# A change to a kernel

A Trainium2 kernel in raw Bass. Each change is traced through the code before it is run; then its result is given, and at the end why.

## The inputs

From the reference program:

~~~python
D_MODEL = 1024
BATCH = 1
SEQ = 2048
DEPTH = 1
DEC_BATCH = 1
DEC_SEQ = 512
PAST_LEN = 128
N_MIXERS = 4
D_FF = 4 * D_MODEL
EPS = 1e-6
POOL_WINDOWS = (2, 4, 8, 16)
N_POOL_GROUPS = len(POOL_WINDOWS)
POOL_GROUP = D_MODEL // N_POOL_GROUPS
CONV_WIDTH = 31
SGU_WIDTH = D_MODEL
SGU_HEADS = 4
SGU_HEAD_DIM = SGU_WIDTH // SGU_HEADS
SGU_CHUNK = 128
FNET_GROUPS = 4
FNET_GROUP = D_MODEL // FNET_GROUPS
N_POOL_LAYERS = (DEPTH - 0 + N_MIXERS - 1) // N_MIXERS
N_CONV_LAYERS = (DEPTH - 1 + N_MIXERS - 1) // N_MIXERS
N_SGU_LAYERS = (DEPTH - 2 + N_MIXERS - 1) // N_MIXERS
N_FNET_LAYERS = (DEPTH - 3 + N_MIXERS - 1) // N_MIXERS
kernel_name = "interleaved_pool_conv_sgu_fourier_encoder"
_drawn_inputs = setup_inputs
def setup_inputs(seed: int = 0) -> dict:
    key = jax.random.key(seed)
    ks = jax.random.split(key, 32)
    D = D_MODEL
    def nrm(k, shape, scale):
        return jax.random.normal(k, shape, jnp.float32) * scale
    def gain(k, shape):
        return 1.0 + 0.05 * jax.random.normal(k, shape, jnp.float32)
    return {
        "x_prompt": nrm(ks[0], (BATCH, SEQ, D), 1.0),
        "x_sample": nrm(ks[1], (DEC_BATCH, DEC_SEQ, D), 1.0),
        "norm_mix_g": gain(ks[2], (DEPTH, D)),
        "norm_mlp_g": gain(ks[3], (DEPTH, D)),
        "w_up": nrm(ks[4], (DEPTH, D, D_FF), D ** -0.5),
        "w_down": nrm(ks[5], (DEPTH, D_FF, D), D_FF ** -0.5),
        "final_norm_g": gain(ks[6], (D,)),
        "pool_w": nrm(ks[7], (N_POOL_LAYERS, N_POOL_GROUPS, POOL_GROUP, POOL_GROUP), POOL_GROUP ** -0.5),
        "pool_scale": gain(ks[8], (N_POOL_LAYERS, D)),
        "conv_w_in": nrm(ks[9], (N_CONV_LAYERS, D, 2 * D), D ** -0.5),
        "conv_b_in": nrm(ks[10], (N_CONV_LAYERS, 2 * D), 0.02),
        "conv_dw": nrm(ks[11], (N_CONV_LAYERS, CONV_WIDTH, D), CONV_WIDTH ** -0.5),
        "conv_dw_b": nrm(ks[12], (N_CONV_LAYERS, D), 0.02),
        "conv_ln_g": gain(ks[13], (N_CONV_LAYERS, D)),
        "conv_ln_b": nrm(ks[14], (N_CONV_LAYERS, D), 0.02),
        "conv_w_out": nrm(ks[15], (N_CONV_LAYERS, D, D), D ** -0.5),
        "conv_b_out": nrm(ks[16], (N_CONV_LAYERS, D), 0.02),
        "sgu_w_in": nrm(ks[17], (N_SGU_LAYERS, D, 2 * SGU_WIDTH), D ** -0.5),
        "sgu_b_in": nrm(ks[18], (N_SGU_LAYERS, 2 * SGU_WIDTH), 0.02),
        "sgu_ln_g": gain(ks[19], (N_SGU_LAYERS, SGU_WIDTH)),
        "sgu_ln_b": nrm(ks[20], (N_SGU_LAYERS, SGU_WIDTH), 0.02),
        "sgu_ws": nrm(ks[21], (N_SGU_LAYERS, SGU_HEADS, SGU_CHUNK, SGU_CHUNK), SGU_CHUNK ** -0.5),
        "sgu_bs": gain(ks[22], (N_SGU_LAYERS, SGU_HEADS, SGU_CHUNK)),
        "sgu_w_out": nrm(ks[23], (N_SGU_LAYERS, SGU_WIDTH, D), SGU_WIDTH ** -0.5),
        "sgu_b_out": nrm(ks[24], (N_SGU_LAYERS, D), 0.02),
        "fnet_w_out": nrm(ks[25], (N_FNET_LAYERS, D, D), D ** -0.5),
        "fnet_b_out": nrm(ks[26], (N_FNET_LAYERS, D), 0.02),
    }
def setup_inputs(seed=0):
    import zlib
    import numpy as np
    out = dict(_drawn_inputs(seed))
    spreads = {}
    factors = {}
    for name, (base, spread) in spreads.items():
        noise = np.random.default_rng([zlib.crc32(name.encode()), seed]).standard_normal(out[name].shape)
        drawn = base * np.exp(spread * noise) if base else spread * noise
        out[name] = __import__('jax').numpy.asarray(drawn.astype(out[name].dtype))
    for name, factor in factors.items():
        out[name] = (out[name] * factor).astype(out[name].dtype)
    return out
~~~

## The kernel

This version passes the check below. Parts that the changes do not touch are left out, as marked.

~~~python
from contextlib import ExitStack
import concourse.bass as bass
from concourse import mybir
from concourse.alu_op_type import AluOpType as ALU
P = 128
D = 1024
F = 4096
GT = 512
GROUPS = 5
EPS = 1e-6
WINDOWS = 4
WC = D // WINDOWS
CT = WC // P
HALO = 8
HT = GT + 2 * HALO
NORMS = GT // P + 1
FC = 256
CHUNKS = F // FC
FT = FC // P
DT = D // P
TT = GT // P
HALF = 512
NH = D // HALF
OUTS = TT * NH
RING = 4
MIX_PAIRS = WINDOWS
PAIRS = CHUNKS // 2
PAIR_OUTS = 2 * OUTS
MIX_PAIR_OUTS = PAIR_OUTS + TT
GROUP_OUTS = PAIRS * PAIR_OUTS + WINDOWS * TT
# ... lines 31 to 44 stand in the diff
        def sb(name, shape, dt=f32):
            return ctx.enter_context(nc.sbuf_tensor(name, shape, dt))
        def pb(name, shape):
# ... lines 48 to 61 stand in the diff
        a_lo = sb("a_lo", [P, 2, FT, GT], f32r)
        wd_last_hi = h2_hi[:, 0:FT * NH, :]
        wd_last_lo = h2_lo[:, 0:FT * NH, :]
        acc = sb("acc", [P, TT, D])
        xr = sb("xr", [P, TT, D])
        xh = sb("xh", [2 * HALO, D])
        xw = sb("xw", [P, NORMS, WC])
        ht = sb("ht", [P, CT, HT])
        sums = [sb(f"sums{i}", [P, CT, HT]) for i in range(2)]
        end_scale = sb("end_scale", [P, WINDOWS, CT, 2, HALO])
        dt_hi = sb("dt_hi", [P, CT, GT], f32r)
        dt_lo = sb("dt_lo", [P, CT, GT], f32r)
        junk = dt_hi[:, :, :].rearrange("p c t -> p (c t)")
        x1 = sb("x1", [P, TT, D])
        pw_hi = sb("pw_hi", [P, WINDOWS * CT, WC], f32r)
        pw_lo = sb("pw_lo", [P, WINDOWS * CT, WC], f32r)
        g_fin_b = sb("g_fin_b", [P, D])
        g_mix_c = sb("g_mix_c", [P, DT])
        g_mlp_c = sb("g_mlp_c", [P, DT])
        ident = sb("ident", [P, P])
        power = sb("power", [P, NORMS])
        eps = sb("eps", [P, NORMS])
        ms_x = sb("ms_x", [P, NORMS])
        me_x = sb("me_x", [P, NORMS])
        rs_x = sb("rs_x", [P, NORMS])
        ms_m = sb("ms_m", [P, TT])
        me_m = sb("me_m", [P, TT])
        rs_m = sb("rs_m", [P, TT])
        ms_f = sb("ms_f", [P, TT])
        me_f = sb("me_f", [P, TT])
# ... lines 92 to 100 stand in the diff
        const_set = sem("const_set")
# ... lines 102 to 108 stand in the diff
        wd_hi_done = sem("wd_hi_done")
        wd_lo_done = sem("wd_lo_done")
        up_done = sem("up_done")
        relu_done = sem("relu_done")
        square_done = sem("square_done")
        a_hi_done = sem("a_hi_done")
        a_lo_done = sem("a_lo_done")
        ring_full = sem("ring_full")
        ring_read = sem("ring_read")
# ... lines 118 to 123 stand in the diff
        xw_done = sem("xw_done")
        x_turned = sem("x_turned")
        ht_done = sem("ht_done")
        summed = sem("summed")
        diff_done = sem("diff_done")
        dt_hi_done = sem("dt_hi_done")
        dt_lo_done = sem("dt_lo_done")
        ms_m_done = sem("ms_m_done")
        me_m_done = sem("me_m_done")
        rs_m_done = sem("rs_m_done")
        x1n_done = sem("x1n_done")
# ... lines 135 to 140 left out
        final_done = sem("final_done")
        block = ctx.enter_context(nc.Block())
        def ring_base(g):
# ... lines 144 to 179 stand in the diff
            def load_halos(m):
                sp.dma_start(xh[:, :], halos[m]).then_inc(halo_in, 16)
            def load_ends(m):
                sp.dma_start(end_scale[:, :, :, :, :], ends[m]).then_inc(ends_in, 16)
            def store(g):
                for j in range(TT):
                    sp.wait_ge(final_done, TT * g + j + 1)
                    sp.dma_start(out[g, j * P:(j + 1) * P, :], acc[:, j, :]).then_inc(acc_moved, 16)
# ... lines 188 to 217 stand in the diff
                    step(n0 + CHUNKS - 1, CHUNKS - 1, 0)
# ... lines 219 to 230 stand in the diff
            group(GROUPS - 2, True, False)
            group(GROUPS - 1, False, False)
# ... lines 233 to 259 stand in the diff
                    if j > 0:
                        act.wait_ge(ms_x_done, NORMS * m + j)
                    rows, src = (P, xr[:, j, :]) if j < TT else (2 * HALO, xh[:, :])
                    mean_square(src, ms_x[0:rows, j:j + 1], rows).then_inc(ms_x_done, 1)
            def norm_rows(m, w):
                act.wait_ge(rs_x_done, m + 1)
                for j in range(NORMS):
# ... lines 267 to 275 stand in the diff
                    act.wait_ge(x_turned, TURNS * v + c + 1)
                    nc.scalar.copy(ht[:, c, HALO:HALO + GT], mix_ps[:, c, :]).then_inc(ht_done, 1)
                act.wait_ge(x_turned, TURNS * v + TURNS)
                both = ht[:, :, :].rearrange("p c (a b) -> p c a b", b=HALO)[:, :, 0:HT // HALO:HT // HALO - 1, :]
                src = mix_ps[:, 0, 0:CT * P].rearrange("p (c a b) -> p c a b", c=CT, b=HALO)[:, :, 0:2, :]
                nc.scalar.copy(both, src).then_inc(ht_done, 1)
            def split_pooled(m, w):
                act.wait_ge(diff_done, WINDOWS * m + w + 1)
                nc.scalar.copy(dt_hi[:, :, :], sums[w % 2][:, :, HALO:HALO + GT]).then_inc(dt_hi_done, 1)
            def mixed_stats(m, outs):
                act.wait_ge(ring_read, outs)
                for j in range(TT):
                    if j > 0:
                        act.wait_ge(ms_m_done, TT * m + j)
                    mean_square(x1[:, j, :], ms_m[:, j:j + 1]).then_inc(ms_m_done, 1)
            def norm_mixed(m):
                act.wait_ge(rs_m_done, m + 1)
                for j in range(TT):
                    nc.scalar.activation(xr[:, j, :], x1[:, j, :], ACT.Copy,
                                         scale=rs_m[:, j:j + 1]).then_inc(x1n_done, 1)
            def split_h2(m, d):
                act.wait_ge(transposed, DT * m + d + 1)
                nc.scalar.activation(h2_hi[:, d, :], mix_ps[:, d % 2, :], ACT.Copy,
                                     scale=g_mlp_c[:, d:d + 1]).then_inc(h2_hi_done, 1)
            def final_stats(g, outs_before):
                for j in range(TT):
                    act.wait_ge(ring_read, outs_before + NH * (j + 1))
# ... lines 303 to 357 stand in the diff
                outs = ring_base(g)
                for w in range(MIX_PAIRS):
# ... lines 360 to 386 stand in the diff
            with act.Fori(0, PAIRS - 1) as i:
# ... lines 388 to 395 stand in the diff
                nc.scalar.copy(wd_last_hi[:, NH * t:NH * (t + 1), :],
                               wd_raw[:, t, :].rearrange("p (h e) -> p h e", h=NH)).then_inc(wd_hi_done, 1)
# ... lines 398 to 407 stand in the diff
                    dve.wait_ge(wd_hi_done, FT * n + t + 1)
                    nc.vector.tensor_tensor(wd_lo[:, t, :], wd_raw[:, t, :], wd_hi[:, t, :].bitcast(f32),
                                            ALU.subtract).then_inc(wd_lo_done, 1)
# ... lines 411 to 420 left out
            def add_pooled(m, w, outs):
                for j in range(TT):
                    c = ds(w * WC, WC)
                    dve.wait_ge(ring_full, outs + j + 1)
# ... lines 425 to 431 stand in the diff
            def split_pooled(m, w):
                dve.wait_ge(dt_hi_done, WINDOWS * m + w + 1)
                nc.vector.tensor_tensor(dt_lo[:, :, :], sums[w % 2][:, :, HALO:HALO + GT],
                                        dt_hi[:, :, :].bitcast(f32), ALU.subtract).then_inc(dt_lo_done, 1)
            def split_h2(m, d):
                dve.wait_ge(h2_hi_done, DT * m + d + 1)
                nc.vector.scalar_tensor_tensor(h2_lo[:, d, :], mix_ps[:, d % 2, :], g_mlp_c[:, d:d + 1],
                                               h2_hi[:, d, :].bitcast(f32),
                                               ALU.mult, ALU.subtract).then_inc(h2_lo_done, 1)
            def finish(g, j):
                dve.wait_ge(rs_f_done, TT * g + j + 1)
                nc.vector.scalar_tensor_tensor(acc[:, j, :], acc[:, j, :], rs_f[:, j:j + 1], g_fin_b[:, :],
                                               ALU.mult, ALU.mult).then_inc(final_done, 1)
# ... lines 445 to 475 stand in the diff
            split_wu(1, 1)
            def step(n, slot, outs, after={}, first_of=None):
# ... lines 478 to 489 stand in the diff
                step(n, 0, outs, first_of=first_of)
                step(n + 1, 1, outs + OUTS)
            def mix_pair(g, w):
# ... lines 493 to 498 left out
            with dve.Fori(0, GROUPS - 1) as g:
# ... lines 500 to 504 left out
                    pair(n0 + 2 * i + 1, outs + WINDOWS * TT + i * PAIR_OUTS)
                n = n0 + CHUNKS - 1
                last = outs + GROUP_OUTS - PAIR_OUTS
# ... lines 508 to 521 stand in the diff
            g = GROUPS - 1
            n0 = CHUNKS * g
            pair(n0 + 1, LAST_BASE, first_of=g)
# ... lines 525 to 547 left out
        def _(pool):
# ... lines 549 to 564 left out
                rms(ms_m[:, :], me_m[:, :], rs_m[:, :], TT, me_m_done, m + 1, rs_m_done)
            def final_rms(g):
                for j in range(TT):
# ... lines 568 to 575 stand in the diff
                n0 = CHUNKS * g
# ... lines 577 to 583 stand in the diff
                with pool.Fori(2 * MIX_PAIRS + 1, CHUNKS) as i:
                    squares(n0 + i + 1)
                final_rms(g)
            n0 = CHUNKS * (GROUPS - 1)
            with pool.Fori(1, CHUNKS) as i:
                squares(n0 + i)
            final_rms(GROUPS - 1)
# ... lines 591 to 605 stand in the diff
                    pe.wait_ge(relu_done, FT * (n - 1) + t + 1)
                    up_tile(n, t)
# ... lines 608 to 624 left out
            def down(n, slot, outs, final=False, after={}):
                down_ready(n)
                for o in range(OUTS):
                    down_out(slot, outs, o, final)
                    for work in after.get(o, []):
# ... lines 630 to 636 stand in the diff
                                                   xw[:, j, c * P:(c + 1) * P], ident[:, :])
                    last.then_inc(x_turned, 1)
            def turn_halos(m, w):
                pe.wait_ge(ht_done, TURNS * (WINDOWS * m + w) + 1)
                for c in range(CT):
# ... lines 642 to 649 stand in the diff
                        pe.wait_ge(ring_read, outs + j + 1 - RING)
# ... lines 651 to 659 stand in the diff
                    pe.wait_ge(ht_done, TURNS * WINDOWS * (m + 1))
                else:
                    pe.wait_ge(h2_lo_done, DT * m + d - 1)
                for j in range(TT):
                    last = nc.tensor.transpose(mix_ps[:, d % 2, j * P:(j + 1) * P],
# ... lines 665 to 686 stand in the diff
            with pe.Fori(0, GROUPS - 1) as g:
                n0 = CHUNKS * g
                outs = ring_base(g)
# ... lines 690 to 706 left out
                    down(n, 1, outs_i + OUTS)
                n = n0 + CHUNKS - 1
# ... lines 709 to 721 stand in the diff
            n0 = CHUNKS * (GROUPS - 1)
            with pe.Fori(0, PAIRS - 1) as i:
# ... lines 724 to 736 left out
    scale = np.ones((GROUPS, WINDOWS, 2, HALO), np.float32)
# ... lines 738 to 744 left out
    scale = np.broadcast_to(scale[:, None, :, None], (GROUPS, P, WINDOWS, CT, 2, HALO))
    return np.ascontiguousarray(scale)
def kernel(x_prompt, x_sample, norm_mix_g, norm_mlp_g, w_up, w_down, final_norm_g, pool_w, pool_scale, **unused):
# ... lines 748 to 752 left out
    for seq in seqs:
        edge = np.zeros((HALO, D), np.float32)
        rows = np.concatenate([edge, seq, edge])
        for at in range(0, len(seq), GT):
            halos.append(np.concatenate([rows[at:at + HALO], rows[at + HALO + GT:at + HT]]))
# ... lines 758 to 765 stand in the diff
        "g_mlp": np.ascontiguousarray(np.asarray(norm_mlp_g)[0].reshape(DT, P).T),
        "g_fin": np.ascontiguousarray(np.asarray(final_norm_g)),
# ... lines 768 to 778 left out
~~~

## The check

Each version is built for the chip and then run in the instruction-level simulator with its race detector on. The run must end, and the outputs must be finite and agree with the reference within bounds. A version can fail by a data race, a semaphore race, a deadlock, NaN or inf, wrong values, a read of memory that it has not written, or a refusal by the build. The simulator fills memory that was never written with NaN and refuses most reads of bytes that still belong to an earlier tile.

## Change 1, to the kernel above

~~~diff
--- before.py
+++ after.py
@@ -31,14 +31,16 @@
 ACC_LOADS = 2 * 16
 FIRST_OUTS = WINDOWS * TT
 TURNS = CT + 1
+TURN_ORDER = (3, 2, 1, 0)
+POOL_ORDER = (3, 1, 0, 2)
+ACT_ROWS = (0, 1)
+DVE_ROWS = (2, 3)
 SUM_STEPS = [sum(v + 2 for v in range(w)) for w in range(WINDOWS + 1)]
 def build(nc, x, halos, w_up, w_down, pool_w, pool_scale, g_mix, g_mlp, g_fin, ends, ident_in, out):
     f32 = mybir.dt.float32
     f32r = mybir.dt.float32r
     ACT = mybir.ActivationFunctionType
     ds = bass.ds
-    w_up_v = w_up.rearrange("(t p) f -> p t f", p=P)
-    w_down_v = w_down.rearrange("(t p) d -> p t d", p=P)
     pool_w_v = pool_w.rearrange("g (t p) e -> p (g t) e", p=P)
     ctx = ExitStack()
     with ctx:
@@ -48,14 +50,20 @@
             return ctx.enter_context(nc.psum_tensor(name, shape, f32))
         def sem(name):
             return ctx.enter_context(nc.semaphore(name))
+        with ExitStack() as rooms:
+            def room(name, shape):
+                return rooms.enter_context(nc.sbuf_tensor(name, shape, f32))
+            first_rows = room("first_rows", [P, TT, D])
+            first_ht = [room(f"first_ht{w}", [P, CT, HT]) for w in range(WINDOWS - 1)]
+            first_sums = [[room(f"first_sums{w}{i}", [P, CT, HT]) for i in range(2)] for w in (1, 2)]
         h2_hi = sb("h2_hi", [P, DT, GT], f32r)
         h2_lo = sb("h2_lo", [P, DT, GT], f32r)
-        wu_raw = sb("wu_raw", [P, DT, FC])
-        wu_hi = sb("wu_hi", [P, DT, FC], f32r)
-        wu_lo = sb("wu_lo", [P, DT, FC], f32r)
-        wd_raw = sb("wd_raw", [P, FT, D])
         wd_hi = sb("wd_hi", [P, FT, D], f32r)
         wd_lo = sb("wd_lo", [P, FT, D], f32r)
+        wu_raw = sb("wu_raw", [P, FT, DT, P])
+        wu_hi = sb("wu_hi", [P, FT, DT, P], f32r)
+        wu_lo = sb("wu_lo", [P, FT, DT, P], f32r)
+        wd_raw = sb("wd_raw", [P, FT, D])
         relu = sb("relu", [P, FT, GT])
         square = sb("square", [P, FT, GT])
         a_hi = sb("a_hi", [P, 2, FT, GT], f32r)
@@ -92,9 +100,17 @@
         rs_f = sb("rs_f", [P, TT])
         pw_raw = acc[:, 0:2, :].rearrange("p a (b e) -> p (a b) e", e=WC)
         scale_b = acc[:, 2, :]
+        first_halos = relu[0:2 * HALO, :, :].rearrange("p c t -> p (c t)")
+        first_ht = first_ht + [ht]
+        first_room = [sums, *first_sums, sums]
+        first_dt = [(dt_hi[:, :, :], dt_lo[:, :, :]), (h2_hi[:, 0:CT, :], h2_hi[:, CT:2 * CT, :])]
         up_ps = pb("up_ps", [P, FT, HALF])
         ring_ps = pb("ring_ps", [P, RING, HALF])
         mix_ps = pb("mix_ps", [P, 2, HALF])
+        first_banks = [(mix_ps[:, 0, :], mix_ps[:, 1, :]), (ring_ps[:, 0, :], ring_ps[:, 1, :]),
+                       (ring_ps[:, 2, :], ring_ps[:, 3, :]), (up_ps[:, 1, :], mix_ps[:, 0, :])]
+        first_halo_bank = up_ps[:, 0, 0:WINDOWS * CT * 2 * HALO].rearrange(
+            "p (w c t) -> p w c t", w=WINDOWS, c=CT)
         acc_moved = sem("acc_moved")
         g_mix_in = sem("g_mix_in")
         gain_in = sem("gain_in")
@@ -102,7 +118,7 @@
         pool_scaled = sem("pool_scaled")
         pool_hi = sem("pool_hi")
         pool_lo = sem("pool_lo")
-        wu_in = sem("wu_in")
+        wu_in = [sem(f"wu_in{t}") for t in range(FT)]
         wu_hi_done = sem("wu_hi_done")
         wu_lo_done = sem("wu_lo_done")
         wd_in = sem("wd_in")
@@ -118,6 +134,9 @@
         xr_in = [sem(f"xr_in{j}") for j in range(TT)]
         halo_in = sem("halo_in")
         ends_in = sem("ends_in")
+        first_normed = [sem(f"first_normed{h}") for h in range(NH)]
+        first_summed = [sem(f"first_summed{w}") for w in range(WINDOWS)]
+        first_x1n = [sem(f"first_x1n{h}") for h in range(NH)]
         ms_x_done = sem("ms_x_done")
         me_x_done = sem("me_x_done")
         rs_x_done = sem("rs_x_done")
@@ -144,36 +163,42 @@
             return FIRST_OUTS + g * GROUP_OUTS
         LAST_BASE = ring_base(GROUPS - 1)
         MIX_END = MIX_PAIRS * MIX_PAIR_OUTS
-        def window_sums(engine, eng, m, w):
-            eng.wait_ge(ends_in, 16 * (m + 1))
-            eng.wait_ge(ht_done, TURNS * (WINDOWS * m + w + 1))
-            done = SUM_STEPS[WINDOWS] * m + SUM_STEPS[w]
+        def window_sums(engine, eng, w, ht, room, done_sem, done):
             src = ht
             for level in range(w + 1):
                 shift = 2 ** level
                 last = level == w
                 first = HALO - 2 ** w
                 n = GT + 2 ** (w + 1) - 2 * shift
-                dst, to = sums[level % 2], (2 ** w if last else 0)
+                dst, to = room[level % 2], (2 ** w if last else 0)
                 engine.tensor_tensor(dst[:, :, first + to:first + to + n], src[:, :, first:first + n],
-                                     src[:, :, first + shift:first + shift + n], ALU.add).then_inc(summed, 1)
+                                     src[:, :, first + shift:first + shift + n], ALU.add).then_inc(done_sem, 1)
                 done = done + 1
-                eng.wait_ge(summed, done)
+                eng.wait_ge(done_sem, done)
                 src = dst
             ends_of = src[:, :, HALO:HALO + GT].rearrange("p c (a b) -> p c a b", b=HALO)
             both = ends_of[:, :, 0:GT // HALO:GT // HALO - 1, :]
-            engine.tensor_tensor(both, both, end_scale[:, w, :, :, :], ALU.mult).then_inc(summed, 1)
+            engine.tensor_tensor(both, both, end_scale[:, w, :, :, :], ALU.mult).then_inc(done_sem, 1)
+        def sum_first(engine, eng, w):
+            eng.wait_ge(ends_in, 16)
+            eng.wait_ge(ht_done, TURNS * (TURN_ORDER.index(w) + 1))
+            window_sums(engine, eng, w, first_ht[w], first_room[w], first_summed[w], 0)
+        def pooled(w):
+            return first_room[w][w % 2][:, :, HALO:HALO + GT]
         @block.sync
         def _(sp):
-            def load_wu(n, k):
-                sp.dma_start(wu_raw[:, :, :], w_up_v[:, :, ds(k * FC, FC)]).then_inc(wu_in, 16)
-            def load_wd(n, k):
-                sp.dma_start(wd_raw[:, :, :], w_down_v[:, ds(k * FT, FT), :]).then_inc(wd_in, 16)
+            def load_wu(k, t):
+                sp.dma_start(wu_raw[:, t, :, :], w_up[k, t]).then_inc(wu_in[t], 16)
+            def next_wu(n, k):
+                for t in range(FT):
+                    sp.wait_ge(wu_lo_done, FT * (n - 1) + t + 1)
+                    load_wu(k, t)
+            def load_wd(k):
+                sp.dma_start(wd_raw[:, :, :], w_down[k]).then_inc(wd_in, 16)
             def step(n, k, k_next):
-                sp.wait_ge(wu_lo_done, 2 * n + 2)
-                load_wu(n + 1, k_next)
-                sp.wait_ge(wd_lo_done, 2 * n)
-                load_wd(n, k)
+                next_wu(n + 1, k_next)
+                sp.wait_ge(wd_lo_done, FT * n)
+                load_wd(k)
             def load_rows(m):
                 for j in range(TT):
                     sp.dma_start(xr[:, j, :], x[m, j * P:(j + 1) * P, :]).then_inc(xr_in[j], 16)
@@ -188,30 +213,35 @@
             def prefetch_rows(m):
                 sp.wait_ge(transposed, DT * m)
                 load_rows(m)
-                sp.wait_ge(xw_done, NORMS * WINDOWS * m)
+                sp.wait_ge(xw_done, NORMS * WINDOWS * (m - 1))
                 load_halos(m)
-                sp.wait_ge(summed, SUM_STEPS[WINDOWS] * m)
+                sp.wait_ge(summed, SUM_STEPS[WINDOWS] * (m - 1))
                 load_ends(m)
             load_rows(0)
             load_halos(0)
+            sp.dma_start(g_mix_c[:, :], g_mix).then_inc(g_mix_in, 16)
+            sp.dma_start(scale_b, pool_scale.partition_broadcast(P)).then_inc(acc_moved, 16)
+            sp.dma_start(pw_raw, pool_w_v).then_inc(acc_moved, 16)
+            sp.dma_start(ident[:, :], ident_in).then_inc(gain_in, 16)
             load_ends(0)
-            sp.dma_start(pw_raw, pool_w_v).then_inc(acc_moved, 16)
-            sp.dma_start(scale_b, pool_scale.partition_broadcast(P)).then_inc(acc_moved, 16)
-            sp.dma_start(g_mix_c[:, :], g_mix).then_inc(g_mix_in, 16)
             sp.dma_start(g_mlp_c[:, :], g_mlp).then_inc(gain_in, 16)
-            sp.dma_start(ident[:, :], ident_in).then_inc(gain_in, 16)
             sp.dma_start(g_fin_b[:, :], g_fin.partition_broadcast(P)).then_inc(gain_in, 16)
-            load_wu(0, 0)
-            load_wd(0, 0)
-            sp.wait_ge(wu_lo_done, 2)
-            load_wu(1, 1)
-            prefetch_rows(1)
-            sp.wait_ge(wu_lo_done, 4)
-            load_wu(2, 2)
+            for t in range(FT):
+                load_wu(0, t)
+            load_wd(0)
+            next_wu(1, 1)
+            sp.wait_ge(transposed, DT)
+            load_rows(1)
+            sp.wait_ge(first_normed[0], NORMS)
+            load_halos(1)
+            for w in range(WINDOWS):
+                sp.wait_ge(first_summed[w], w + 2)
+            load_ends(1)
+            next_wu(2, 2)
             def group(g, mixer, prefetch):
                 n0 = CHUNKS * g
                 sp.wait_ge(wd_lo_done, 2 * (n0 + 1))
-                load_wd(n0 + 1, 1)
+                load_wd(1)
                 with sp.Fori(2, CHUNKS - 1) as k:
                     step(n0 + k, k, k + 1)
                 if mixer:
@@ -219,12 +249,11 @@
                     step(n0 + CHUNKS, 0, 1)
                 else:
                     sp.wait_ge(wd_lo_done, 2 * (n0 + CHUNKS - 1))
-                    load_wd(n0 + CHUNKS - 1, CHUNKS - 1)
+                    load_wd(CHUNKS - 1)
                 if prefetch:
                     prefetch_rows(g + 2)
                 if mixer:
-                    sp.wait_ge(wu_lo_done, 2 * (n0 + CHUNKS + 2))
-                    load_wu(n0 + CHUNKS + 2, 2)
+                    next_wu(n0 + CHUNKS + 2, 2)
                 store(g)
             with sp.Fori(0, GROUPS - 2) as g:
                 group(g, True, True)
@@ -233,27 +262,29 @@
             sp.wait_ge(acc_moved, ACC_LOADS + 16 * TT * GROUPS)
         @block.scalar
         def _(act):
-            def split_wu(n):
-                for h in range(2):
-                    act.wait_ge(wu_in, 16 * (n + 1))
-                    act.wait_ge(up_done, FT * n)
-                    s = slice(h * DT // 2, (h + 1) * DT // 2)
-                    nc.scalar.copy(wu_hi[:, s, :], wu_raw[:, s, :]).then_inc(wu_hi_done, 1)
+            def split_wu(n, t, first=False):
+                act.wait_ge(wu_in[t], 16 * (n + 1))
+                if not first:
+                    act.wait_ge(up_done, FT * (n - 1) + t + 1)
+                nc.scalar.copy(wu_hi[:, t, :, :], wu_raw[:, t, :, :]).then_inc(wu_hi_done, 1)
             def split_wd(n, outs_before):
                 for t in range(FT):
                     act.wait_ge(wd_in, 16 * (n + 1))
                     act.wait_ge(ring_full, outs_before)
                     nc.scalar.copy(wd_hi[:, t, :], wd_raw[:, t, :]).then_inc(wd_hi_done, 1)
-            def activate(n, slot, first=False):
+            def activate(n, slot, t, first=False):
+                act.wait_ge(up_done, FT * n + t + 1)
+                if not first:
+                    act.wait_ge(square_done, FT * (n - 1) + t + 1)
+                nc.scalar.activation(relu[:, t, :], up_ps[:, t, :], ACT.Relu).then_inc(relu_done, 1)
+                act.wait_ge(relu_done, FT * n + t + 1)
+                nc.scalar.activation(a_hi[:, slot, t, :], relu[:, t, :], ACT.Square).then_inc(a_hi_done, 1)
+            def follow_up(n, slot, first=False):
                 for t in range(FT):
-                    act.wait_ge(up_done, FT * n + t + 1)
-                    if not first:
-                        act.wait_ge(square_done, FT * (n - 1) + t + 1)
-                    nc.scalar.activation(relu[:, t, :], up_ps[:, t, :], ACT.Relu).then_inc(relu_done, 1)
-                    act.wait_ge(relu_done, FT * n + t + 1)
-                    nc.scalar.activation(a_hi[:, slot, t, :], relu[:, t, :], ACT.Square).then_inc(a_hi_done, 1)
-            def mean_square(src, dst, rows=P):
-                return nc.scalar.activation(junk[0:rows, :], src, ACT.Square, scale=D ** -0.5, accum_out=dst)
+                    activate(n, slot, t, first)
+                    split_wu(n + 1, t)
+            def mean_square(src, dst, rows=P, squares=junk):
+                return nc.scalar.activation(squares[0:rows, :], src, ACT.Square, scale=D ** -0.5, accum_out=dst)
             def row_stats(m):
                 for j in range(NORMS):
                     act.wait_ge(xr_in[j] if j < TT else halo_in, 16 * (m + 1))
@@ -267,9 +298,6 @@
                     rows, src = (P, xr[:, j, ds(w * WC, WC)]) if j < TT else (2 * HALO, xh[:, ds(w * WC, WC)])
                     nc.scalar.activation(xw[0:rows, j, :], src, ACT.Copy,
                                          scale=rs_x[0:rows, j:j + 1]).then_inc(xw_done, 1)
-            def next_norm_rows(m, w):
-                act.wait_ge(x_turned, TURNS * (WINDOWS * m + w))
-                norm_rows(m, w)
             def keep_turned(m, w):
                 v = WINDOWS * m + w
                 for c in range(CT):
@@ -303,55 +331,79 @@
                     if j > 0:
                         act.wait_ge(ms_f_done, TT * g + j)
                     mean_square(acc[:, j, :], ms_f[:, j:j + 1]).then_inc(ms_f_done, 1)
-            act.wait_ge(const_set, 4)
-            row_stats(0)
-            norm_rows(0, 0)
-            for w in range(WINDOWS):
-                if w > 0:
-                    act.wait_ge(diff_done, w)
-                keep_turned(0, w)
-                if w + 1 < WINDOWS:
-                    next_norm_rows(0, w + 1)
-                if w == 0:
-                    for q in range(2):
-                        act.wait_ge(pool_scaled, 4 * q + 4)
-                        nc.scalar.copy(pw_hi[:, 4 * q:4 * q + 4, :],
-                                       pw_raw[:, 4 * q:4 * q + 4, :]).then_inc(pool_hi, 1)
-                else:
-                    act.wait_ge(ring_full, TT * w)
-                split_pooled(0, w)
-            for h in range(2):
-                act.wait_ge(wu_in, 16)
-                nc.scalar.copy(wu_hi[:, h * DT // 2:(h + 1) * DT // 2, :],
-                               wu_raw[:, h * DT // 2:(h + 1) * DT // 2, :]).then_inc(wu_hi_done, 1)
-            mixed_stats(0, FIRST_OUTS)
-            norm_mixed(0)
+            act.wait_ge(const_set, 3)
+            for j in ACT_ROWS:
+                act.wait_ge(xr_in[j], 16)
+                mean_square(xr[:, j, :], ms_x[:, j:j + 1], squares=first_rows[:, j, :]).then_inc(ms_x_done, 1)
+            act.wait_ge(halo_in, 16)
+            mean_square(xh[:, :], ms_x[0:2 * HALO, TT:TT + 1], 2 * HALO).then_inc(ms_x_done, 1)
+            def first_norm(h):
+                c = slice(h * HALF, (h + 1) * HALF)
+                act.wait_ge(rs_x_done, 1)
+                for j in ACT_ROWS:
+                    nc.scalar.activation(first_rows[:, j, c], xr[:, j, c], ACT.Copy,
+                                         scale=rs_x[:, j:j + 1]).then_inc(first_normed[h], 1)
+                nc.scalar.activation(first_halos[:, c], xh[:, c], ACT.Copy,
+                                     scale=rs_x[0:2 * HALO, TT:TT + 1]).then_inc(first_normed[h], 1)
+            def first_keep(i):
+                to = first_ht[TURN_ORDER[i]]
+                for c in range(CT):
+                    act.wait_ge(x_turned, TURNS * i + c + 1)
+                    nc.scalar.copy(to[:, c, HALO:HALO + GT], first_banks[i][c]).then_inc(ht_done, 1)
+                act.wait_ge(x_turned, TURNS * i + TURNS)
+                both = to[:, :, :].rearrange("p c (a b) -> p c a b", b=HALO)[:, :, 0:HT // HALO:HT // HALO - 1, :]
+                src = first_halo_bank[:, TURN_ORDER[i], :, :].rearrange("p c (a b) -> p c a b", b=HALO)
+                nc.scalar.copy(both, src).then_inc(ht_done, 1)
+            def first_split(i):
+                act.wait_ge(diff_done, i + 1)
+                if i > 1:
+                    act.wait_ge(ring_full, TT * (i - 1))
+                nc.scalar.copy(first_dt[i % 2][0], pooled(POOL_ORDER[i])).then_inc(dt_hi_done, 1)
+            first_norm(1)
+            first_keep(0)
+            first_keep(1)
+            first_norm(0)
+            first_keep(2)
+            first_keep(3)
+            for q in range(2):
+                act.wait_ge(pool_scaled, 4 * q + 4)
+                nc.scalar.copy(pw_hi[:, 4 * q:4 * q + 4, :], pw_raw[:, 4 * q:4 * q + 4, :]).then_inc(pool_hi, 1)
+            first_split(0)
+            first_split(1)
+            for t in range(FT):
+                split_wu(0, t, first=True)
+            first_split(2)
+            first_split(3)
+            act.wait_ge(ring_read, FIRST_OUTS)
+            for j in ACT_ROWS:
+                mean_square(x1[:, j, :], ms_m[:, j:j + 1], squares=first_rows[:, j, :]).then_inc(ms_m_done, 1)
+            act.wait_ge(rs_m_done, 1)
+            for h in range(NH):
+                c = slice(h * HALF, (h + 1) * HALF)
+                for j in ACT_ROWS:
+                    nc.scalar.activation(xr[:, j, c], x1[:, j, c], ACT.Copy,
+                                         scale=rs_m[:, j:j + 1]).then_inc(first_x1n[h], 1)
             act.wait_ge(gain_in, 48)
             for d in range(DT):
                 split_h2(0, d)
-            activate(0, 0, first=True)
-            split_wu(1)
+            follow_up(0, 0, first=True)
             def pair(n, outs):
                 split_wd(n - 1, outs)
-                activate(n, 1)
-                split_wu(n + 1)
+                follow_up(n, 1)
                 split_wd(n, outs + OUTS)
-                activate(n + 1, 0)
-                split_wu(n + 2)
+                follow_up(n + 1, 0)
             def mix_pair(g, w):
                 n = CHUNKS * g + 2 * w + 1
                 outs = ring_base(g) + w * MIX_PAIR_OUTS
                 split_wd(n - 1, outs)
                 if w == 0:
                     row_stats(g + 1)
-                activate(n, 1)
-                split_wu(n + 1)
-                next_norm_rows(g + 1, w)
+                follow_up(n, 1)
+                norm_rows(g + 1, w)
                 act.wait_ge(dt_lo_done, WINDOWS * (g + 1) + w)
                 keep_turned(g + 1, w)
                 split_wd(n, outs + OUTS)
-                activate(n + 1, 0)
-                split_wu(n + 2)
+                follow_up(n + 1, 0)
                 split_pooled(g + 1, w)
             with act.Fori(0, GROUPS - 1) as g:
                 n0 = CHUNKS * g
@@ -360,27 +412,26 @@
                     mix_pair(g, w)
                 n = n0 + 2 * MIX_PAIRS + 1
                 split_wd(n - 1, outs + MIX_END)
-                activate(n, 1)
-                split_wu(n + 1)
+                follow_up(n, 1)
                 mixed_stats(g + 1, outs + MIX_END)
                 norm_mixed(g + 1)
                 split_wd(n, outs + MIX_END + OUTS)
-                activate(n + 1, 0)
-                split_wu(n + 2)
+                follow_up(n + 1, 0)
                 with act.Fori(1, PAIRS - 1 - MIX_PAIRS) as i:
                     pair(n0 + 2 * (i + MIX_PAIRS) + 1, outs + MIX_END + i * PAIR_OUTS)
                 last = outs + GROUP_OUTS - PAIR_OUTS
                 n = n0 + CHUNKS - 1
                 split_wd(n - 1, last)
-                activate(n, 1)
+                activate(n, 1, 0)
+                split_wu(n + 1, 0)
+                activate(n, 1, 1)
                 split_h2(g + 1, 0)
                 split_h2(g + 1, 1)
-                split_wu(n + 1)
+                split_wu(n + 1, 1)
                 for d in range(2, DT):
                     split_h2(g + 1, d)
                 split_wd(n, last + OUTS)
-                activate(n + 1, 0)
-                split_wu(n + 2)
+                follow_up(n + 1, 0)
                 final_stats(g, last + OUTS)
                 act.wait_ge(ms_f_done, TT * (g + 1))
             n0 = CHUNKS * (GROUPS - 1)
@@ -388,8 +439,9 @@
                 pair(n0 + 2 * i + 1, LAST_BASE + i * PAIR_OUTS)
             last = LAST_BASE + (PAIRS - 1) * PAIR_OUTS
             split_wd(n0 + CHUNKS - 2, last)
-            activate(n0 + CHUNKS - 1, 1)
             n = n0 + CHUNKS - 1
+            for t in range(FT):
+                activate(n, 1, t)
             for t in range(FT):
                 act.wait_ge(wd_in, 16 * (n + 1))
                 act.wait_ge(up_done, FT * (n + 1))
@@ -398,10 +450,9 @@
             final_stats(GROUPS - 1, last + OUTS)
         @block.vector
         def _(dve):
-            def split_wu(n, h):
-                s = slice(h * DT // 2, (h + 1) * DT // 2)
-                dve.wait_ge(wu_hi_done, 2 * n + h + 1)
-                nc.vector.tensor_tensor(wu_lo[:, s, :], wu_raw[:, s, :], wu_hi[:, s, :].bitcast(f32),
+            def split_wu(n, t):
+                dve.wait_ge(wu_hi_done, FT * n + t + 1)
+                nc.vector.tensor_tensor(wu_lo[:, t, :, :], wu_raw[:, t, :, :], wu_hi[:, t, :, :].bitcast(f32),
                                         ALU.subtract).then_inc(wu_lo_done, 1)
             def split_wd(n):
                 for t in range(FT):
@@ -425,7 +476,7 @@
                     nc.vector.tensor_tensor(x1[:, j, c], ring_ps[:, j, 0:WC], xr[:, j, c],
                                             ALU.add).then_inc(ring_read, 1)
             def subtract_own(m, w):
-                dve.wait_ge(summed, SUM_STEPS[WINDOWS] * m + SUM_STEPS[w + 1])
+                dve.wait_ge(summed, SUM_STEPS[WINDOWS] * (m - 1) + SUM_STEPS[w + 1])
                 s = sums[w % 2][:, :, HALO:HALO + GT]
                 nc.vector.scalar_tensor_tensor(s, s, 0.5 ** (w + 1), ht[:, :, HALO:HALO + GT],
                                                ALU.mult, ALU.subtract).then_inc(diff_done, 1)
@@ -445,31 +496,65 @@
             nc.vector.memset(power[:, :], -0.5).then_inc(const_set, 1)
             nc.vector.memset(eps[:, :], EPS).then_inc(const_set, 1)
             nc.vector.memset(ms_x[:, :], 1.0).then_inc(const_set, 1)
+            for j in DVE_ROWS:
+                dve.wait_ge(xr_in[j], 16)
+                if j == DVE_ROWS[0]:
+                    dve.wait_ge(const_set, 3)
+                nc.vector.scalar_tensor_tensor(first_rows[:, j, :], xr[:, j, :], 1.0 / D, xr[:, j, :],
+                                               ALU.mult, ALU.mult,
+                                               accum_out=ms_x[:, j:j + 1]).then_inc(ms_x_done, 1)
             nc.vector.memset(xw[:, TT, :], 0.0).then_inc(const_set, 1)
+            for h in (1, 0):
+                c = slice(h * HALF, (h + 1) * HALF)
+                for j in DVE_ROWS:
+                    dve.wait_ge(rs_x_done, 1)
+                    nc.vector.tensor_scalar(first_rows[:, j, c], xr[:, j, c], rs_x[:, j:j + 1], None,
+                                            ALU.mult).then_inc(first_normed[h], 1)
             dve.wait_ge(acc_moved, ACC_LOADS)
             dve.wait_ge(g_mix_in, 16)
             for q in range(WINDOWS * CT):
                 nc.vector.scalar_tensor_tensor(pw_raw[:, q, :], pw_raw[:, q, :], g_mix_c[:, q:q + 1],
                                                scale_b[:, (q // CT) * WC:(q // CT + 1) * WC],
                                                ALU.mult, ALU.mult).then_inc(pool_scaled, 1)
-            for w in range(WINDOWS):
-                if w > 0:
-                    dve.wait_ge(dt_lo_done, w)
-                window_sums(nc.vector, dve, 0, w)
-                subtract_own(0, w)
-                if w == 0:
-                    for q in range(2):
-                        s = slice(4 * q, 4 * q + 4)
-                        dve.wait_ge(pool_hi, q + 1)
-                        nc.vector.tensor_tensor(pw_lo[:, s, :], pw_raw[:, s, :], pw_hi[:, s, :].bitcast(f32),
-                                                ALU.subtract).then_inc(pool_lo, 1)
-                split_pooled(0, w)
-                if w > 0:
-                    add_pooled(0, w - 1, (w - 1) * TT)
-            add_pooled(0, WINDOWS - 1, FIRST_OUTS - TT)
+            def first_subtract(i):
+                w = POOL_ORDER[i]
+                dve.wait_ge(first_summed[w], w + 2)
+                nc.vector.scalar_tensor_tensor(pooled(w), pooled(w), 0.5 ** (w + 1),
+                                               first_ht[w][:, :, HALO:HALO + GT],
+                                               ALU.mult, ALU.subtract).then_inc(diff_done, 1)
+            def first_split(i):
+                dve.wait_ge(dt_hi_done, i + 1)
+                hi, lo = first_dt[i % 2]
+                nc.vector.tensor_tensor(lo, pooled(POOL_ORDER[i]), hi.bitcast(f32),
+                                        ALU.subtract).then_inc(dt_lo_done, 1)
+            sum_first(nc.vector, dve, POOL_ORDER[0])
+            first_subtract(0)
+            sum_first(nc.vector, dve, POOL_ORDER[1])
+            first_subtract(1)
+            first_split(0)
+            dve.wait_ge(dt_lo_done, 1)
+            sum_first(nc.vector, dve, POOL_ORDER[2])
+            first_subtract(2)
+            first_split(1)
+            add_pooled(0, POOL_ORDER[0], 0)
+            first_split(2)
+            first_subtract(3)
+            add_pooled(0, POOL_ORDER[1], TT)
+            first_split(3)
+            add_pooled(0, POOL_ORDER[2], 2 * TT)
+            add_pooled(0, POOL_ORDER[3], 3 * TT)
+            dve.wait_ge(ring_read, FIRST_OUTS)
+            for j in DVE_ROWS:
+                nc.vector.scalar_tensor_tensor(first_rows[:, j, :], x1[:, j, :], 1.0 / D, x1[:, j, :],
+                                               ALU.mult, ALU.mult,
+                                               accum_out=ms_m[:, j:j + 1]).then_inc(ms_m_done, 1)
+            for h in range(NH):
+                c = slice(h * HALF, (h + 1) * HALF)
+                for j in DVE_ROWS:
+                    dve.wait_ge(rs_m_done, 1)
+                    nc.vector.tensor_scalar(xr[:, j, c], x1[:, j, c], rs_m[:, j:j + 1], None,
+                                            ALU.mult).then_inc(first_x1n[h], 1)
             dve.wait_ge(gain_in, 48)
-            split_wu(0, 0)
-            split_wu(0, 1)
             for d in range(DT):
                 split_h2(0, d)
             split_wu(1, 0)
@@ -478,12 +563,13 @@
                 split_wd(n - 1)
                 for t in range(FT):
                     split_a(n - 1, slot, t)
+                split_wu(n + 1, 0)
                 if first_of is not None:
                     dve.wait_ge(acc_moved, ACC_LOADS + 16 * TT * first_of)
                 for o in range(OUTS):
                     add_down(outs, o, acc if first_of is None else x1)
-                    if o < 2:
-                        split_wu(n + 1, o)
+                    if o == 0:
+                        split_wu(n + 1, 1)
                     for work in after.get(o, []):
                         work()
             def pair(n, outs, first_of=None):
@@ -508,14 +594,15 @@
                 split_wd(n - 1)
                 split_a(n - 1, 0, 0)
                 split_a(n - 1, 0, 1)
+                split_wu(n + 1, 0)
                 split_h2(g + 1, 0)
                 split_h2(g + 1, 1)
                 for o in range(OUTS):
                     add_down(last, o)
-                    if o < 2:
-                        split_wu(n + 1, o)
-                    if o + 2 < DT:
-                        split_h2(g + 1, o + 2)
+                    if o == 0:
+                        split_wu(n + 1, 1)
+                    elif o + 1 < DT:
+                        split_h2(g + 1, o + 1)
                 step(n + 1, 1, last + OUTS,
                      {NH * (j + 2) - 1: [lambda j=j: finish(g, j)] for j in range(TT - 1)})
                 finish(g, TT - 1)
@@ -568,8 +655,23 @@
                     c = slice(j, j + 1)
                     pool.wait_ge(ms_f_done, TT * g + j + 1)
                     rms(ms_f[:, c], me_f[:, c], rs_f[:, c], 1, me_f_done, TT * g + j + 1, rs_f_done)
-            pool.wait_ge(const_set, 4)
+            def next_sums(m, w):
+                pool.wait_ge(ends_in, 16 * (m + 1))
+                pool.wait_ge(ht_done, TURNS * (WINDOWS * m + w + 1))
+                window_sums(nc.gpsimd, pool, w, ht, sums, summed,
+                            SUM_STEPS[WINDOWS] * (m - 1) + SUM_STEPS[w])
+            pool.wait_ge(const_set, 3)
             row_rms(0)
+            sum_first(nc.gpsimd, pool, 2)
+            for q in range(2):
+                s = slice(4 * q, 4 * q + 4)
+                pool.wait_ge(pool_hi, q + 1)
+                nc.gpsimd.tensor_tensor(pw_lo[:, s, :], pw_raw[:, s, :], pw_hi[:, s, :].bitcast(f32),
+                                        ALU.subtract).then_inc(pool_lo, 1)
+            for t in range(FT):
+                pool.wait_ge(wu_hi_done, t + 1)
+                nc.gpsimd.tensor_tensor(wu_lo[:, t, :, :], wu_raw[:, t, :, :], wu_hi[:, t, :, :].bitcast(f32),
+                                        ALU.subtract).then_inc(wu_lo_done, 1)
             mixed_rms(0)
             squares(0, first=True)
             with pool.Fori(0, GROUPS - 1) as g:
@@ -577,7 +679,7 @@
                 row_rms(g + 1)
                 for w in range(MIX_PAIRS):
                     squares(n0 + 2 * w + 1)
-                    window_sums(nc.gpsimd, pool, g + 1, w)
+                    next_sums(g + 1, w)
                     squares(n0 + 2 * w + 2)
                 squares(n0 + 2 * MIX_PAIRS + 1)
                 mixed_rms(g + 1)
@@ -591,15 +693,13 @@
         @block.tensor
         def _(pe):
             def up_tile(n, t, each=lambda d: None):
-                c = slice(t * P, (t + 1) * P)
+                pe.wait_ge(wu_lo_done, FT * n + t + 1)
                 for d in range(DT):
-                    if t == 0 and d % (DT // 2) == 0:
-                        pe.wait_ge(wu_lo_done, 2 * n + d // (DT // 2) + 1)
                     each(d)
                     o = up_ps[:, t, :]
-                    nc.tensor.matmul(o, wu_hi[:, d, c], h2_hi[:, d, :], start=(d == 0), stop=False)
-                    nc.tensor.matmul(o, wu_hi[:, d, c], h2_lo[:, d, :], start=False, stop=False)
-                    last = nc.tensor.matmul(o, wu_lo[:, d, c], h2_hi[:, d, :], start=False, stop=(d == DT - 1))
+                    nc.tensor.matmul(o, wu_hi[:, t, d, :], h2_hi[:, d, :], start=(d == 0), stop=False)
+                    nc.tensor.matmul(o, wu_hi[:, t, d, :], h2_lo[:, d, :], start=False, stop=False)
+                    last = nc.tensor.matmul(o, wu_lo[:, t, d, :], h2_hi[:, d, :], start=False, stop=(d == DT - 1))
                 last.then_inc(up_done, 1)
             def up(n):
                 for t in range(FT):
@@ -630,7 +730,7 @@
                         work()
             def turn_window(m, w):
                 v = WINDOWS * m + w
-                pe.wait_ge(xw_done, NORMS * (v + 1))
+                pe.wait_ge(xw_done, NORMS * (v + 1 - WINDOWS))
                 for c in range(CT):
                     for j in range(TT):
                         last = nc.tensor.transpose(mix_ps[:, c, j * P:(j + 1) * P],
@@ -642,8 +742,9 @@
                     last = nc.tensor.transpose(mix_ps[:, 0, c * P:(c + 1) * P],
                                                xw[:, TT, c * P:(c + 1) * P], ident[:, :])
                 last.then_inc(x_turned, 1)
-            def pool_out(m, w, outs, first=False):
-                pe.wait_ge(dt_lo_done, WINDOWS * m + w + 1)
+            def pool_out(m, w, outs, dt=(dt_hi, dt_lo), place=None, first=False):
+                hi, lo = dt
+                pe.wait_ge(dt_lo_done, WINDOWS * m + (w if place is None else place) + 1)
                 for j in range(TT):
                     r = slice(j * P, (j + 1) * P)
                     if not first:
@@ -651,9 +752,9 @@
                     dst = ring_ps[:, j, 0:WC]
                     for c in range(CT):
                         q = w * CT + c
-                        nc.tensor.matmul(dst, dt_hi[:, c, r], pw_hi[:, q, :], start=(c == 0), stop=False)
-                        nc.tensor.matmul(dst, dt_hi[:, c, r], pw_lo[:, q, :], start=False, stop=False)
-                        last = nc.tensor.matmul(dst, dt_lo[:, c, r], pw_hi[:, q, :], start=False, stop=(c == CT - 1))
+                        nc.tensor.matmul(dst, hi[:, c, r], pw_hi[:, q, :], start=(c == 0), stop=False)
+                        nc.tensor.matmul(dst, hi[:, c, r], pw_lo[:, q, :], start=False, stop=False)
+                        last = nc.tensor.matmul(dst, lo[:, c, r], pw_hi[:, q, :], start=False, stop=(c == CT - 1))
                     last.then_inc(ring_full, 1)
             def transpose(m, d):
                 if d < 2:
@@ -665,22 +766,33 @@
                                                xr[:, j, d * P:(d + 1) * P], ident[:, :])
                 last.then_inc(transposed, 1)
             pe.wait_ge(gain_in, 48)
-            for w in range(WINDOWS):
-                if w > 0:
-                    pe.wait_ge(ht_done, TURNS * w)
-                turn_window(0, w)
-                turn_halos(0, w)
-                if w == 1:
-                    pe.wait_ge(pool_lo, 2)
-                if w > 0:
-                    pool_out(0, w - 1, (w - 1) * TT, first=(w == 1))
-            pool_out(0, WINDOWS - 1, FIRST_OUTS - TT)
-            pe.wait_ge(x1n_done, TT)
-            transpose(0, 0)
-            transpose(0, 1)
+            for i, w in enumerate(TURN_ORDER):
+                pe.wait_ge(first_normed[w // 2], NORMS)
+                for c in range(CT):
+                    if (i, c) == (WINDOWS - 1, CT - 1):
+                        pe.wait_ge(ht_done, 1)
+                    ch = slice(w * WC + c * P, w * WC + (c + 1) * P)
+                    for j in range(TT):
+                        last = nc.tensor.transpose(first_banks[i][c][:, j * P:(j + 1) * P],
+                                                   first_rows[:, j, ch], ident[:, :])
+                    last.then_inc(x_turned, 1)
+                for c in range(CT):
+                    ch = slice(w * WC + c * P, w * WC + (c + 1) * P)
+                    last = nc.tensor.transpose(first_halo_bank[:, w, c, :], first_halos[:, ch],
+                                               ident[0:2 * HALO, 0:2 * HALO])
+                last.then_inc(x_turned, 1)
+            pe.wait_ge(ht_done, TURNS * WINDOWS)
+            pe.wait_ge(pool_lo, 2)
+            for i, w in enumerate(POOL_ORDER):
+                pool_out(0, w, i * TT, dt=first_dt[i % 2], place=i, first=(i == 0))
+            def first_transpose(d):
+                pe.wait_ge(first_x1n[d // (DT // NH)], TT)
+                transpose(0, d)
+            first_transpose(0)
+            first_transpose(1)
             def next_tile(d):
                 if d + 2 < DT:
-                    transpose(0, d + 2)
+                    first_transpose(d + 2)
                 pe.wait_ge(h2_lo_done, d + 1)
             up_tile(0, 0, next_tile)
             up_tile(0, 1)
@@ -709,13 +821,13 @@
                 last = outs + GROUP_OUTS - PAIR_OUTS
                 up(n)
                 down_ready(n - 1)
-                pe.wait_ge(x1n_done, TT * (g + 2))
+                pe.wait_ge(x1n_done, TT * (g + 1))
                 transpose(g + 1, 0)
                 transpose(g + 1, 1)
                 for o in range(OUTS):
                     down_out(0, last, o)
-                    if o + 2 < DT:
-                        transpose(g + 1, o + 2)
+                    if 0 < o < DT - 1:
+                        transpose(g + 1, o + 1)
                 pe.wait_ge(h2_lo_done, DT * (g + 2))
                 up(n + 1)
                 down(n, 1, last + OUTS)
@@ -758,8 +870,8 @@
     arrays = {
         "x": np.concatenate(seqs).reshape(GROUPS, GT, D),
         "halos": np.stack(halos),
-        "w_up": np.ascontiguousarray(np.asarray(w_up)[0]),
-        "w_down": np.ascontiguousarray(np.asarray(w_down)[0]),
+        "w_up": np.ascontiguousarray(np.asarray(w_up)[0].reshape(DT, P, CHUNKS, FT, P).transpose(2, 3, 1, 0, 4)),
+        "w_down": np.ascontiguousarray(np.asarray(w_down)[0].reshape(CHUNKS, FT, P, D).transpose(0, 2, 1, 3)),
         "pool_w": np.ascontiguousarray(np.asarray(pool_w)[0]),
         "pool_scale": np.ascontiguousarray(np.asarray(pool_scale)[0]),
         "g_mix": np.ascontiguousarray(np.asarray(norm_mix_g)[0].reshape(DT, P).T),
~~~

### Trace

1. Hunks in order.
- Constants `TURN_ORDER`, `POOL_ORDER`, `ACT_ROWS`, `DVE_ROWS`.
- `rooms`: `first_rows` [P,4,1024], three `first_ht`, four `first_sums` [P,2,528], freed before `h2_hi` is allocated; the weight buffers are reordered and `wu_*` become [P,FT,DT,P].
- Views `first_halos` (on `relu`), `first_dt` (on `dt_*` and `h2_hi`), `first_banks`, `first_halo_bank` (`up_ps` bank 0).
- `wu_in` per tile; new `first_normed`, `first_summed`, `first_x1n`.
- `window_sums` takes its buffers and semaphore as arguments.
- SP: per-tile `load_wu`, shifted counts, new opening.
- ACT: `split_wu(n,t)`, `follow_up`, new opening; `next_norm_rows` is removed together with its `x_turned` wait.
- DVE, Pool: new openings; `pw_lo` and the first `wu_lo` move to Pool.
- PE: new opening, shifted counts, h2 transposes moved by one output.
- Host: weights pre-tiled.

2. Room addresses, per partition, if the freed bytes are handed out again from the same base (the allocator is not printed). `first_rows` 0–16384. `first_ht0..2` 16384–29056, 4224 bytes each. `first_sums` 29056–45952. Successors: `h2_hi` 0–16384, `h2_lo` 16384–32768, `wd_hi` 32768–40960, `wd_lo` 40960–49152. The `wu_*` buffers start at 49152, clear of the rooms. No space is added.

3. `first_dt[1]` is `h2_hi[:, 0:4]`, bytes 0–8192, which are `first_rows[:, 0:2]`. Does ACT's `first_split(1)` overwrite rows PE still reads? It follows `first_keep(3)`, whose wait `x_turned >= 12` covers every opening transpose. DVE's half waits `dt_hi_done >= 2`. The order holds. PE then reads the bytes as `h2_hi`, the name last written.

4. Later junk squares into `first_rows[:, j]` for `ms_m`. ACT and DVE both wait `ring_read >= 16`; each `add_pooled` waits on `ring_full`, raised by the last matmul of each output, so PE's reads of `h2_hi` are complete. `first_rows` is only written here. `split_h2(0,d)` then writes `h2_hi[:, d]` after `transposed`, which follows `first_x1n`, `rs_m_done` and `ms_m_done`. `h2_lo[:, d]` over `first_ht` and `first_sums10` comes later than `first_split(3)`. `wd_hi` is first written in `split_wd(0, outs)` after `ring_full >= 16`; all pooled reads precede that through `dt_lo_done`.

5. `ms_x` start. `const_set` reaches 3 on the three memsets. The fourth, `xw[:, TT]`, is issued after DVE's own wait for 3, so no other increment can meet 3 first on DVE. ACT writes columns 0, 1, 4 and DVE columns 2, 3: five increments of `ms_x_done`. ACT's squares go to `first_rows[:,0]`, `first_rows[:,1]` and `junk`, three distinct regions. The wait inside `row_rms` is left out.

6. `first_normed[h]`: ACT gives 3, DVE 2, total 5 = `NORMS`. PE waits `first_normed[1]` for w=3,2 (columns 512–1023) and `[0]` for w=1,0. ACT runs `first_norm(1)`, keeps 0 and 1, then `first_norm(0)`; PE needs nothing from `[0]` for i=0,1, so no cycle. SP's `load_halos(1)` waits `first_normed[0] >= 5`, covering the last `xh` read, since h=0 comes last on ACT's in-order queue. `first_x1n[h]` totals 4 = `TT`.

7. Main banks. i=0 uses `mix_ps` 0,1; i=1 `ring_ps` 0,1; i=2 `ring_ps` 2,3; i=3 `up_ps` 1 and `mix_ps` 0. The reuse of `mix_ps` 0 waits `ht_done >= 1`, ACT's first copy. The ring is reused after `ht_done >= 12`. Both close on those lines.

8. Halo bank. `first_halo_bank` is 4·2·16 = 128 columns of `up_ps[:, 0]`, a single bank on all 128 partitions. PE writes w=3 at columns 96–127 (`x_turned` 3), w=2 at 64–95 (`x_turned` 6), w=1 at 32–63 (9), w=0 at 0–31 (12). ACT's `first_keep(0)` reads columns 96–127 after `x_turned >= 3` and raises `ht_done` to 3. What holds PE's w=2 halo transposes until that read ends? For i=1 PE waits only `first_normed[1]`, already met. The sole `ht_done` wait in the loop is for 1, at (3,1). So the read and the write are unordered in one bank. For i=2, `first_normed[0]` includes ACT increments issued after `first_keep(1)`, which orders the w=1 write after reads 0 and 1. For i=3, ACT's read of columns 32–63 in `first_keep(2)` (`ht_done` 9) against PE's write of columns 0–31 is again unordered. The Trainium skill, PSUM — Partial Sum Buffer, states that a TensorE write and a ScalarE read in the same bank and quadrant collide even on disjoint columns, and that guards must be by bank. Two unordered pairs stand: a PSUM bank conflict, although the bytes are disjoint.

9. Sums and differences. w=3 (DVE) uses `sums` and `ht`; w=1 `first_sums1*`; w=2 (Pool) `first_sums2*`; w=0 reuses `sums[0]` after `dt_lo_done >= 1`, while pooled(3) sits in `sums[1]`. Waits on `ht_done` are 3, 9, 12 and 6, matching `TURN_ORDER`. `first_summed[w]` ends at w+2. ACT's `first_split(2)` overwrites `dt_hi` after `ring_full >= 4`; DVE's `dt_lo` follows `dt_hi_done >= 3`. ACT's i=3 waits `ring_full >= 8`. PE's second `pool_out` needs `ring_read` 1..4 from `add_pooled(0,3,0)`, which comes before DVE's `first_split(2)`; the chain advances.

10. `wu` counts. Pool raises `wu_lo_done` to 1, 2; DVE's `split_wu(1,0)` waits `wu_hi_done >= 3`, behind `up_done`, so after Pool. `next_wu(1,1)` waits 1, 2; `next_wu(2,2)` waits 3, 4. `split_wu(n,t)` waits `up_done >= 2(n-1)+t+1`, the last reader of `wu_hi[:, t]`. In the last group `follow_up` reaches chunk 79 at i=6, the final load. Host shape [16,2,128,8,128] gives `w_up[k,t]` = [128,8,128].

11. Removed `x_turned` wait before `norm_rows(g+1,w)`. The earlier `keep_turned` on ACT waits for the final `x_turned` count of the previous window, so `xw` is free. For m=1, w=0 `xw` has had no PE reader. Shifted counts: `xw_done` 5 for m=1, w=0; `summed` 2 for the same; `x1n_done` 4 at g=0. All agree with group 0 no longer incrementing them.

12. End of group. DVE runs `split_wu(n+1,0)`, h2 0 and 1, `add_down` 0, `split_wu(n+1,1)`, then h2 o+1 for o=1..6. PE's `transpose(g+1,2)` after output 1 waits for h2_lo 0, done earlier on DVE. ACT's `split_wu(n+1,1)` precedes h2 2 and depends only on SP and `up(n)`. No cycle shows.

13. Operands. Pool touches SBUF only. The halo transpose takes [16,128] with `ident[0:16,0:16]` into [128,16] fp32. Float32r buffers now alias fp32-written rooms, but each matmul operand is written under its f32r name; a refusal cannot be shown from the printed lines.

14. Weighing. Counts, aliases and deadlock checks close. The open fault is step 8: PE's w=2 halo transposes and ACT's read of the w=3 halos share `up_ps` bank 0 with no semaphore between them, on every schedule, early in the run. The doubt is whether the detector judges by bank or by bytes; by bytes the version would likely pass. The forecast is a data race by PSUM bank conflict.

Verdict before the run: it fails with a data race (chance of passing: 35 in 100).

### Result

The version failed with a data race.

~~~text
PsumBankConflict: PSUM bank conflict (core 0): Activation READ(up_ps) and the earlier PE WRITE(up_ps) both use PSUM bank 0, partitions 0-31, and nothing orders them: the earlier instruction is PE instruction #20 and engine Activation is only synchronized with PE instructions through #10.
Prior Instruction I-2991 :  PE Matmult out=[dt.float32@up_ps_set+80:[[1024, 128], [1, 16]]] in=[dt.float32@ident_set:[[128, 16], [1, 16]], dt.float32@relu_set+640:[[1024, 16], [1, 128]]] start_tensor_calc=True stop_tensor_calc=True is_transpose=True tile_size=(32, 128) tile_position=(0, 0)  update:S[x_turned]++1
Current Instruction I-377 : ACT TensorCopy wait:S[x_turned]>=3 out=[dt.float32@ht_set:[[1056, 128], [528, 2], [520, 2], [1, 8]]] in=[dt.float32@up_ps_set+96:[[1024, 128], [1, 32]]]  update:S[ht_done]++1
~~~

## Trying a fix

Step 8 found it. PE instruction #20 is the second w=2 halo transpose: `up_ps` column 2·32+16=80, `relu` column 640. ACT's I-377 reads columns 96–127, synchronized through #10, the end of w=3. Each later halo write needs `ht_done >= TURNS * i`; the wait also closes i=3.

~~~diff
--- before.py
+++ after.py
@@ -777,4 +777,6 @@
                                                    first_rows[:, j, ch], ident[:, :])
                     last.then_inc(x_turned, 1)
+                if i > 0:
+                    pe.wait_ge(ht_done, TURNS * i)
                 for c in range(CT):
                     ch = slice(w * WC + c * P, w * WC + (c + 1) * P)
~~~

The waits are 3, 6 and 9, each reached by `first_keep(i - 1)`, which needs only `x_turned` counts already raised, so no cycle forms. An increment to 4 may meet the wait for 3, but it follows the counted ones on ACT. The main transposes still run before the wait and use other banks. The remaining risk is a later fault in the new opening, such as an alias of the rooms, that this early stop hid; the counts traced show none. Chance of passing: 77 in 100.

The patched version passed the check.

The run confirms that the ordered version passes the check; it was not run on a chip. The patch cures the fault. The wait for 6 orders nothing new, since `first_normed[0]` already orders the w=1 write, and no run tested the three waits apart. PE gives up the overlap of its w=2 and w=0 halo transposes with ACT's previous keeps. The top of the loop would also serve, with more order.

## Why change 1 failed

The deciding rule, from the Trainium skill, PSUM — Partial Sum Buffer, is to order two engines by bank and quadrant, not by address. Before the change, `pe.wait_ge(ht_done, TURNS * w)` held each later window of the opening until ACT's reads of the previous one had ended.

On a chip, that page says an overlap in time raises `PSUM_COLLISION` (status 1004) and the colliding read mostly gets wrong data; not run.

The trace in hindsight. Step 8 decided it, and the message settles the doubt of step 14: the detector judges by bank, not by bytes.

Step 2 assumed that the unprinted allocator reuses the freed rooms from the same base, and steps 3 and 4 rest on that. Step 5 left the wait inside `row_rms` unseen. Step 13 left a refusal open; the build accepted the float32r buffers and the 16-row transpose. The failing run stopped before the second pair, at i=3. The patched version orders both pairs and passed.

To carry over. When a change packs several TensorE outputs into disjoint columns of one PSUM bank, check that each write is ordered, before or after and directly or through a chain of waits, against every ScalarE or VectorE access to that bank and quadrant. Disjoint bytes do not remove the need for that order.
